# Ordering on the scalar engine between the attention output copies and the high/low split of the attention result

A Trainium2 kernel in raw Bass, reviewed for correctness before it was run.

## The reference

~~~python
import jax, jax.numpy as jnp
from jax import lax
import numpy as np
D_MODEL = 1024
BATCH = 1
SEQ = 1024
DEPTH = 1
GRID_W = 64
CTX_LEN = 256
N_HEADS = 8
N_KV_HEADS = 2
HEAD_DIM = 128
Q_PER_KV = N_HEADS // N_KV_HEADS
ATTN_WIDTH = N_HEADS * HEAD_DIM
KV_WIDTH = N_KV_HEADS * HEAD_DIM
WINDOW = 128
BLOCK = 128
ROPE_THETA = 10000.0
D_RNN = D_MODEL
N_LRU_BLOCKS = 16
LRU_BLOCK = D_RNN // N_LRU_BLOCKS
LRU_C = 8.0
LRU_CONV_W = 4
LRU_CONV_LEFT = 2
N_DIRS = 2
D_FF = 3 * D_MODEL
FFN_CONV_W = 3
N_MOD = 6
EPS = 1e-6
NEG_INF = -1e30
IN_SPLITS = (D_RNN, D_RNN, ATTN_WIDTH, KV_WIDTH, KV_WIDTH, D_MODEL, D_MODEL)
D_IN = sum(IN_SPLITS)
kernel_name = 'hybrid_rglru_swa_convffn_prefix_dit'
def rms_norm(x, w):
    xf = x.astype(jnp.float32)
    y = xf * lax.rsqrt(jnp.mean(xf * xf, axis=-1, keepdims=True) + EPS)
    return (y * w.astype(jnp.float32)).astype(x.dtype)
def modulate(h, shift, scale):
    return h * (1.0 + scale) + shift
def dwconv(x, w, b, left):
    k_w, ch = w.shape
    y = lax.conv_general_dilated(x, w[:, None, :], window_strides=(1,), padding=[(left, k_w - 1 - left)],
                                 dimension_numbers=('NWC', 'WIO', 'NWC'), feature_group_count=ch)
    return y + b
def split_cols(p):
    idx = np.cumsum(IN_SPLITS)[:-1].tolist()
    return jnp.split(p, idx, axis=-1)
def linear_scan(a, b, h0):
    b = b.at[:, 0].add(a[:, 0] * h0)
    def combine(l, r):
        return (l[0] * r[0], r[0] * l[1] + r[1])
    return lax.associative_scan(combine, (a, b), axis=1)[1]
def rglru_dir(xc, w_a, b_a, w_x, b_x, lam, h0):
    bsz, length, ch = xc.shape
    xf = xc.astype(jnp.float32)
    xg = xf.reshape(bsz, length, N_LRU_BLOCKS, LRU_BLOCK)
    r = jax.nn.sigmoid(jnp.einsum('blnc,ncd->blnd', xg, w_a.astype(jnp.float32)).reshape(bsz, length, ch)
                       + b_a.astype(jnp.float32))
    i = jax.nn.sigmoid(jnp.einsum('blnc,ncd->blnd', xg, w_x.astype(jnp.float32)).reshape(bsz, length, ch)
                       + b_x.astype(jnp.float32))
    log_a = -LRU_C * r * jax.nn.softplus(-lam.astype(jnp.float32))
    a = jnp.exp(log_a)
    b = jnp.sqrt(-jnp.expm1(2.0 * log_a)) * (i * xf)
    return linear_scan(a, b, h0)
def rglru_states(xr, conv_w, conv_b, w_a, b_a, w_x, b_x, lam, h0_f, h0_b):
    xc = dwconv(xr, conv_w, conv_b, LRU_CONV_LEFT)
    h_f = rglru_dir(xc, w_a[0], b_a[0], w_x[0], b_x[0], lam[0], h0_f)
    h_b = jnp.flip(rglru_dir(jnp.flip(xc, axis=1), w_a[1], b_a[1], w_x[1], b_x[1], lam[1], h0_b), axis=1)
    return h_f, h_b
def rglru_output(h_f, h_b, gate, dtype):
    return ((h_f + h_b) * jax.nn.gelu(gate.astype(jnp.float32))).astype(dtype)
def axial_rope_tables(length):
    rows = length // GRID_W
    row = jnp.repeat(jnp.arange(rows), GRID_W)
    col = jnp.tile(jnp.arange(GRID_W), rows)
    half = HEAD_DIM // 2
    inv = ROPE_THETA ** (-jnp.arange(0, half, 2, dtype=jnp.float32) / half)
    ang = jnp.stack([row[:, None] * inv, col[:, None] * inv], axis=1)
    return jnp.cos(ang), jnp.sin(ang)
def apply_rope(x, cos, sin):
    bsz, length, heads, _ = x.shape
    xr = x.astype(jnp.float32).reshape(bsz, length, heads, 2, 2, HEAD_DIM // 4)
    x1, x2 = xr[..., 0, :], xr[..., 1, :]
    cs, sn = cos[None, :, None], sin[None, :, None]
    out = jnp.stack([x1 * cs - x2 * sn, x2 * cs + x1 * sn], axis=-2)
    return out.reshape(bsz, length, heads, HEAD_DIM)
def windowed_attention(q, k, v, kc, vc, sink):
    bsz, length = q.shape[:2]
    nb = length // BLOCK
    qb = (q * HEAD_DIM ** -0.5).reshape(bsz, nb, BLOCK, N_KV_HEADS, Q_PER_KV, HEAD_DIM)
    def neighbours(t):
        tb = t.reshape(bsz, nb, BLOCK, N_KV_HEADS, HEAD_DIM)
        tp = jnp.pad(tb, ((0, 0), (1, 1), (0, 0), (0, 0), (0, 0)))
        return jnp.concatenate([tp[:, :-2], tp[:, 1:-1], tp[:, 2:]], axis=2)
    kw, vw = neighbours(k), neighbours(v)
    s_loc = jnp.einsum('bnqkgd,bnjkd->bnkgqj', qb, kw)
    blk = jnp.arange(nb)[:, None, None]
    qpos = blk * BLOCK + jnp.arange(BLOCK)[None, :, None]
    kpos = (blk - 1) * BLOCK + jnp.arange(3 * BLOCK)[None, None, :]
    valid = (jnp.abs(kpos - qpos) <= WINDOW) & (kpos >= 0) & (kpos < length)
    s_loc = jnp.where(valid[None, :, None, None], s_loc, NEG_INF)
    s_ctx = jnp.einsum('bnqkgd,bckd->bnkgqc', qb, kc)
    sink_l = sink.astype(jnp.float32).reshape(1, 1, N_KV_HEADS, Q_PER_KV, 1)
    m = jnp.maximum(jnp.maximum(s_loc.max(-1), s_ctx.max(-1)), sink_l)
    p_loc = jnp.exp(s_loc - m[..., None])
    p_ctx = jnp.exp(s_ctx - m[..., None])
    denom = p_loc.sum(-1) + p_ctx.sum(-1) + jnp.exp(sink_l - m)
    o = jnp.einsum('bnkgqj,bnjkd->bnkgqd', p_loc, vw) + jnp.einsum('bnkgqc,bckd->bnkgqd', p_ctx, vc)
    o = o / denom[..., None]
    return o.transpose(0, 1, 4, 2, 3, 5).reshape(bsz, length, ATTN_WIDTH)
def context_attention(qc, kc, vc, sink):
    bsz, clen = qc.shape[:2]
    q = (qc * HEAD_DIM ** -0.5).reshape(bsz, clen, N_KV_HEADS, Q_PER_KV, HEAD_DIM)
    s = jnp.einsum('bqkgd,bckd->bkgqc', q, kc)
    sink_l = sink.astype(jnp.float32).reshape(1, N_KV_HEADS, Q_PER_KV, 1)
    m = jnp.maximum(s.max(-1), sink_l)
    p = jnp.exp(s - m[..., None])
    denom = p.sum(-1) + jnp.exp(sink_l - m)
    o = jnp.einsum('bkgqc,bckd->bkgqd', p, vc) / denom[..., None]
    return o.transpose(0, 3, 1, 2, 4).reshape(bsz, clen, ATTN_WIDTH)
def merge_branches(y_rnn, y_attn, g_rnn, g_attn, w_o_rnn, w_o_attn, w_out):
    y = jax.nn.sigmoid(g_rnn) * (y_rnn @ w_o_rnn) + jax.nn.sigmoid(g_attn) * (y_attn @ w_o_attn)
    return y @ w_out
def conv_ffn(h, w_up, conv_w, conv_b, w_down):
    u = dwconv(h @ w_up, conv_w, conv_b, FFN_CONV_W // 2)
    a, v = jnp.split(u, 2, axis=-1)
    return (jax.nn.gelu(a) * v) @ w_down
def setup_inputs(seed: int = 0) -> dict:
    key = jax.random.key(seed)
    ks = jax.random.split(key, 32)
    def nrm(k, shape, scale):
        return jax.random.normal(k, shape, jnp.float32) * scale
    u = jax.random.uniform(ks[14], (DEPTH, N_DIRS, D_RNN), jnp.float32, 0.9, 0.999)
    a0 = u ** (1.0 / LRU_C)
    return {
        'x': nrm(ks[0], (BATCH, SEQ, D_MODEL), 1.0),
        'c': nrm(ks[1], (BATCH, D_MODEL), 1.0),
        'ctx': nrm(ks[2], (BATCH, CTX_LEN, D_MODEL), 1.0),
        'c_ctx': nrm(ks[3], (D_MODEL,), 1.0),
        'w_mod': nrm(ks[4], (DEPTH, D_MODEL, N_MOD * D_MODEL), 0.5 * D_MODEL ** -0.5),
        'b_mod': nrm(ks[5], (DEPTH, N_MOD * D_MODEL), 0.02),
        'norm1_w': 1.0 + nrm(ks[6], (DEPTH, D_MODEL), 0.02),
        'w_in': nrm(ks[7], (DEPTH, D_MODEL, D_IN), D_MODEL ** -0.5),
        'lru_conv_w': nrm(ks[8], (DEPTH, LRU_CONV_W, D_RNN), LRU_CONV_W ** -0.5),
        'lru_conv_b': nrm(ks[9], (DEPTH, D_RNN), 0.02),
        'gate_a_w': nrm(ks[10], (DEPTH, N_DIRS, N_LRU_BLOCKS, LRU_BLOCK, LRU_BLOCK), LRU_BLOCK ** -0.5),
        'gate_a_b': nrm(ks[11], (DEPTH, N_DIRS, D_RNN), 0.02),
        'gate_x_w': nrm(ks[12], (DEPTH, N_DIRS, N_LRU_BLOCKS, LRU_BLOCK, LRU_BLOCK), LRU_BLOCK ** -0.5),
        'gate_x_b': nrm(ks[13], (DEPTH, N_DIRS, D_RNN), 0.02),
        'lru_lambda': jnp.log(a0) - jnp.log1p(-a0),
        'sink_logit': nrm(ks[15], (DEPTH, N_HEADS), 0.5),
        'w_o_rnn': nrm(ks[16], (DEPTH, D_RNN, D_MODEL), D_RNN ** -0.5),
        'w_o_attn': nrm(ks[17], (DEPTH, ATTN_WIDTH, D_MODEL), ATTN_WIDTH ** -0.5),
        'w_out': nrm(ks[18], (DEPTH, D_MODEL, D_MODEL), D_MODEL ** -0.5),
        'norm2_w': 1.0 + nrm(ks[19], (DEPTH, D_MODEL), 0.02),
        'w_up': nrm(ks[20], (DEPTH, D_MODEL, 2 * D_FF), D_MODEL ** -0.5),
        'ffn_conv_w': nrm(ks[21], (DEPTH, FFN_CONV_W, 2 * D_FF), FFN_CONV_W ** -0.5),
        'ffn_conv_b': nrm(ks[22], (DEPTH, 2 * D_FF), 0.02),
        'w_down': nrm(ks[23], (DEPTH, D_FF, D_MODEL), D_FF ** -0.5),
        'final_norm_w': 1.0 + nrm(ks[24], (D_MODEL,), 0.02),
    }
def reference(x, c, ctx, c_ctx, w_mod, b_mod, norm1_w, w_in, lru_conv_w, lru_conv_b, gate_a_w, gate_a_b,
              gate_x_w, gate_x_b, lru_lambda, sink_logit, w_o_rnn, w_o_attn, w_out, norm2_w, w_up,
              ffn_conv_w, ffn_conv_b, w_down, final_norm_w):
    bsz, length, _ = x.shape
    cos, sin = axial_rope_tables(length)
    silu_c = jax.nn.silu(c)
    silu_cc = jax.nn.silu(c_ctx)
    for l in range(DEPTH):
        last = l == DEPTH - 1
        mod_x = (silu_c @ w_mod[l] + b_mod[l])[:, None, :]
        mod_c = (silu_cc @ w_mod[l] + b_mod[l])[None, None, :]
        sh1, sc1, g1, sh2, sc2, g2 = jnp.split(mod_x, N_MOD, axis=-1)
        csh1, csc1, cg1, csh2, csc2, cg2 = jnp.split(mod_c, N_MOD, axis=-1)
        hx = modulate(rms_norm(x, norm1_w[l]), sh1, sc1)
        hc = modulate(rms_norm(ctx, norm1_w[l]), csh1, csc1)
        rx, rgx, qx, kx, vx, gax, gbx = split_cols(hx @ w_in[l])
        rc, rgc, qc, kc, vc, gac, gbc = split_cols(hc @ w_in[l])
        lru = (lru_conv_w[l], lru_conv_b[l], gate_a_w[l], gate_a_b[l], gate_x_w[l], gate_x_b[l], lru_lambda[l])
        zeros = jnp.zeros((bsz, D_RNN), jnp.float32)
        hf_c, hb_c = rglru_states(rc, *lru, zeros, zeros)
        hf_x, hb_x = rglru_states(rx, *lru, hf_c[:, -1], hb_c[:, 0])
        y_rx = rglru_output(hf_x, hb_x, rgx, x.dtype)
        kc_h = kc.reshape(bsz, CTX_LEN, N_KV_HEADS, HEAD_DIM).astype(jnp.float32)
        vc_h = vc.reshape(bsz, CTX_LEN, N_KV_HEADS, HEAD_DIM).astype(jnp.float32)
        q_lat = apply_rope(qx.reshape(bsz, length, N_HEADS, HEAD_DIM), cos, sin)
        k_lat = apply_rope(kx.reshape(bsz, length, N_KV_HEADS, HEAD_DIM), cos, sin)
        v_lat = vx.reshape(bsz, length, N_KV_HEADS, HEAD_DIM).astype(jnp.float32)
        y_ax = windowed_attention(q_lat, k_lat, v_lat, kc_h, vc_h, sink_logit[l]).astype(x.dtype)
        x = x + g1 * merge_branches(y_rx, y_ax, gax, gbx, w_o_rnn[l], w_o_attn[l], w_out[l])
        hx2 = modulate(rms_norm(x, norm2_w[l]), sh2, sc2)
        x = x + g2 * conv_ffn(hx2, w_up[l], ffn_conv_w[l], ffn_conv_b[l], w_down[l])
        if not last:
            y_rc = rglru_output(hf_c, hb_c, rgc, ctx.dtype)
            qc_h = qc.reshape(bsz, CTX_LEN, N_HEADS, HEAD_DIM).astype(jnp.float32)
            y_ac = context_attention(qc_h, kc_h, vc_h, sink_logit[l]).astype(ctx.dtype)
            ctx = ctx + cg1 * merge_branches(y_rc, y_ac, gac, gbc, w_o_rnn[l], w_o_attn[l], w_out[l])
            hc2 = modulate(rms_norm(ctx, norm2_w[l]), csh2, csc2)
            ctx = ctx + cg2 * conv_ffn(hc2, w_up[l], ffn_conv_w[l], ffn_conv_b[l], w_down[l])
    return rms_norm(x, final_norm_w)
_drawn_inputs = setup_inputs
def setup_inputs(seed=0):
    import zlib
    import numpy as np
    out = dict(_drawn_inputs(seed))
    spreads = {}
    factors = {'ctx': 2.918,
     'norm1_w': 6.571,
     'gate_a_b': 21.744,
     'gate_x_b': 8.0,
     'sink_logit': 8.0,
     'norm2_w': 8.0,
     'ffn_conv_b': 8.0,
     'final_norm_w': 8.028}
    for name, (base, spread) in spreads.items():
        noise = np.random.default_rng([zlib.crc32(name.encode()), seed]).standard_normal(out[name].shape)
        drawn = base * np.exp(spread * noise) if base else spread * noise
        out[name] = __import__('jax').numpy.asarray(drawn.astype(out[name].dtype))
    for name, factor in factors.items():
        out[name] = (out[name] * factor).astype(out[name].dtype)
    return out
~~~

## The kernel before

This version failed with a data race:

~~~text
RaceCondition: Single-core race (core 0)
READ(yq_134) without proper synchronization with prior op WRITE(yq_134) which is Activation instruction #422, but this READ is only synchronized with Activation instructions through #421.
Prior Instruction I-7483 : ACT Activation wait:S[o_full]>=16 out=[dt.float32@yq_134_set+4992:[[8192, 128], [1024, 4], [1, 128]]] in=[dt.float32@acc1_set+512:[[1024, 128], [1, 512]], 0, 1, 0] func=ActivationFunctionType.Copy  update:S[o_read]++1
Current Instruction I-7488 : ACT Activation out=[dt.float32r@y_hi_128_set+4096:[[8192, 128], [1, 1024]]] in=[dt.float32@yq_134_set+4096:[[8192, 128], [1, 1024]], 0, 1, 0] func=ActivationFunctionType.Copy  update:S[z_hi_s]++1
~~~

Parts that the change does not touch are left out, as marked.

~~~python
import numpy as np
import concourse.bass as bass
from concourse import mybir
from contextlib import ExitStack
P = 128
D_MODEL, SEQ, CTX = 1024, 1024, 256
GRID_W, N_HEADS, HEAD_DIM, N_KV = 64, 8, 128, 2
Q_PER_KV = N_HEADS // N_KV
KV_WIDTH = N_KV * HEAD_DIM
D_FF = 3 * D_MODEL
LRU_BLOCK, LRU_C, N_MOD = 64, 8.0, 6
EPS, NEG = 1e-6, -1e30
ROPE_THETA = 10000.0
KC = D_MODEL // P
XT = SEQ // P
TT = XT + CTX // P
ALL = CTX + SEQ
HALF = 512
FC = D_FF // P
GRP = 3
NG = FC // GRP
REST = (N_MOD - 2) * D_MODEL
COL_R, COL_RG, COL_Q = 0, D_MODEL, 2 * D_MODEL
COL_K = 3 * D_MODEL
COL_V = COL_K + KV_WIDTH
COL_GA = COL_V + KV_WIDTH
COL_GB = COL_GA + D_MODEL
C_C, C_CCTX, C_N1, C_BMOD, C_LCW, C_LCB = 0, 8, 16, 24, 72, 104
C_GAB, C_GXB, C_LAM, C_N2, C_FN, C_FCB = 112, 128, 144, 160, 168, 176
C_FCW = 224
N_COL = C_FCW + 3 * 2 * FC
W_RC, W_K, W_V = 0, 8, 10
W_S1, W_S2, W_Q, W_S4, W_S5, W_S6 = 12, 28, 44, 52, 68, 76
A_RC, A_K, A_V = 0, 8, 12
A_S1, A_S2, A_Q, A_S4, A_S5, A_S6 = 15, 31, 47, 55, 71, 79
A_ST2, A_UP0 = 79, 80
PER_G = 2 * GRP + KC
PER_2 = 2 * PER_G
A_ST3 = A_UP0 + NG * PER_G
def rope_tables():
# ... lines 41 to 43 left out
    col = np.tile(np.arange(GRID_W), SEQ // GRID_W).astype(np.float32)
# ... lines 45 to 57 left out
def build(nc, D, out):
    f32, f32r = mybir.dt.float32, mybir.dt.float32r
    ALU, ACT, AX = mybir.AluOpType, mybir.ActivationFunctionType, mybir.AxisListType
    ds = bass.ds
    mult, add, sub = ALU.mult, ALU.add, ALU.subtract
    SCALE = float(HEAD_DIM) ** -0.5
    CONST = 16512
    RING = CONST + 6144
    HX = RING + 6 * 4096
    B = HX + 65536
# ... lines 68 to 108 left out
    NXB = 6
# ... lines 110 to 117 left out
    NWM = 4
# ... lines 119 to 122 left out
    ks = sb("ks", B + 4096, [P, SEQ])
    kout = [sb(f"kout{s}", B + 8192 + 5120 * s, [P, ALL]) for s in range(N_KV)]
    vout = sb("vout", B + 18432, [P, TT, KV_WIDTH])
    cosA = sb("cosA", B + 28672, [P, SEQ])
# ... lines 127 to 130 left out
    Y = sb("Y", B, [P, KC, SEQ])
# ... lines 132 to 146 left out
    yq = sb("yq", B, [P, N_HEADS, SEQ])
    khi = sb("khi", B + 32768, [P, N_KV, ALL], f32r)
    klo = sb("klo", B + 43008, [P, N_KV, ALL], f32r)
    vf = sb("vf", B + 53248, [P, TT, KV_WIDTH])
    vc_hi = sb("vc_hi", B + 63488, [P, CTX // P, KV_WIDTH], f32r)
    vc_lo = sb("vc_lo", B + 65536, [P, CTX // P, KV_WIDTH], f32r)
    vl_hi = sb("vl_hi", B + 67584, [P, 3, P], f32r)
    vl_lo = sb("vl_lo", B + 69120, [P, 3, P], f32r)
    kff = sb("kff", B + 70656, [P, N_KV, ALL])
    cosQ = sb("cosQ", B + 80896, [P, SEQ])
    sinQ = sb("sinQ", B + 84992, [P, SEQ])
# ... lines 158 to 161 left out
    NKB = 5
# ... lines 163 to 177 left out
    xT_d = nc.dram_tensor("xT_scratch", [KC, P, SEQ], f32).ap()
    k_d = nc.dram_tensor("k_scratch", [N_KV, P, ALL], f32).ap()
    v_d = nc.dram_tensor("v_scratch", [P, TT, KV_WIDTH], f32).ap()
    t1_d = nc.dram_tensor("t1_scratch", [KC, P, SEQ], f32).ap()
    ctx = ExitStack()
    with ctx:
        acc = [ctx.enter_context(nc.psum_tensor(f"acc{s}", [P, SEQ], f32)) for s in range(2)]
        gp = ctx.enter_context(nc.psum_tensor("gp", [P, 4 * HALF], f32))
# ... lines 186 to 192 left out
        kv_loaded rope_loaded k_hi_s k_lo_s vc_s qv_s s_full s_masked s_max s_neg s_exp s_es s_rden s_norm
        pt_full pt_hi_s pt_lo_s o_full o_read m_prod m_done4 mg_hi mg_lo x1_done sqx_done ssx_done st_full st_root
        st_rstd n2_a n2_hi n2_tmp n2_lo z_hi_s z_lo_s merged q_s v_s
        f_centre f_conv f_gelu f_prod f_hi f_lo passed_sp passed_pool x2_done fin_done o_T o_copied dve_link kf_load""".split()
        S = {n: ctx.enter_context(nc.semaphore(n)) for n in names}
        x_loaded = [ctx.enter_context(nc.semaphore(f"x_loaded{s}")) for s in range(NXB)]
        wm_loaded = [ctx.enter_context(nc.semaphore(f"wm_loaded{s}")) for s in range(NWM)]
        wr_loaded = [ctx.enter_context(nc.semaphore(f"wr_loaded{s}")) for s in range(2)]
        w_loaded = [ctx.enter_context(nc.semaphore(f"w_loaded{s}")) for s in range(2)]
        xT_stored = [ctx.enter_context(nc.semaphore(f"xT_stored{s}")) for s in range(2)]
        acc_read = [ctx.enter_context(nc.semaphore(f"acc_read{s}")) for s in range(2)]
        k_swap = [ctx.enter_context(nc.semaphore(f"k_swap{s}")) for s in range(2)]
        t1_stored = [ctx.enter_context(nc.semaphore(f"t1_stored{s}")) for s in range(2)]
        t1_loaded = [ctx.enter_context(nc.semaphore(f"t1_loaded{s}")) for s in range(2)]
        xr_loaded = [ctx.enter_context(nc.semaphore(f"xr_loaded{s}")) for s in range(2)]
        out_stored = [ctx.enter_context(nc.semaphore(f"out_stored{s}")) for s in range(2)]
# ... lines 209 to 220 left out
        def units(eng, step, finish):
# ... lines 222 to 224 left out
            step(1, 1, 3, (1, 0, 2))
            with eng.Fori(2, XT - 1) as n:
                step(n, 0, 2 * n, (n - 1, 1, 2 * n - 1))
                step(n, 1, 2 * n + 1, (n, 0, 2 * n))
            last = XT - 1
            step(last, 0, 2 * last, (last - 1, 1, 2 * last - 1))
            step(last, 1, 2 * last + 1, (last, 0, 2 * last))
            finish(last, 1, 2 * last + 1)
        def is_edge(n):
            return isinstance(n, int) and n in (0, XT - 1)
        def block_base(n, u):
            if not isinstance(n, int) or 0 < n < XT - 1:
                return 5 * u - 2
            return 4 * u if n == 0 else 5 * (2 * n) - 2 + 4 * (u - 2 * n)
        block = ctx.enter_context(nc.Block())
        @block.sync
        def _(sp):
# ... lines 242 to 351 left out
            for s in range(2):
                load_w(col(w_in, COL_GB, s), W_S4 + 2 * s)
                load_w(col(w_oa, 0, s), W_S4 + 2 * s + 1)
                if s == 0:
                    sp.wait_ge(S["o_read"], N_KV * XT)
                    for e in range(2):
                        sp.wait_ge(t1_stored[e], 16 * KC // 2)
# ... lines 359 to 393 left out
            load_down(NG - 1, tail + PER_G)
            for t in range(XT):
                slot_read(sp, A_ST3 + 1 + t)
                sp.dma_start(out[0, P * t:P * (t + 1), :], otile[t % 2][:, :]).then_inc(out_stored[t % 2], 16)
            for e in range(2):
                sp.wait_ge(out_stored[e], 16 * XT // 2)
        @block.gpsimd
        def _(pool):
# ... lines 402 to 483 left out
            def split_values(n, kh, u):
                if not isinstance(u, int) or u > 0:
                    wait(pool, S["o_full"], u)
                edge = isinstance(n, int) and n in (0, XT - 1)
                t, lo, nl = (2 + (0 if n == 0 else n - 1), 1, 2) if edge else (n + 1, 0, 3)
                v = vf[:, t:t + nl, P * kh:P * (kh + 1)] if isinstance(t, int) else vf[:, ds(t, nl), P * kh:P * (kh + 1)]
# ... lines 490 to 493 left out
            def norm_probs(n, kh, u):
                edge = isinstance(n, int) and n in (0, XT - 1)
                wait(pool, S["s_rden"], 2 * u + 2)
                for h in range(Q_PER_KV):
# ... lines 498 to 542 left out
        def _(pe):
# ... lines 544 to 593 left out
            pe.wait_ge(S["modrow_copied"], 1)
            pe.wait_ge(S["xT_copied"], XT)
            for j in range(2 * KC):
                last = nc.tensor.transpose(acc[0][:, 2 * j:2 * j + 2], mrow[0:2, P * j:P * (j + 1)], ident[0:2, 0:2])
# ... lines 598 to 600 left out
            for n in range(KC):
# ... lines 602 to 604 left out
                half(A_RC + n, W_RC + n, 0, hc_hi, hc_lo, width=CTX, paced="hx_lo_c" if n == 0 else None)\
                    .then_inc(S["acc_full"], 1)
            for kh in range(N_KV):
                product(A_K + 2 * kh, W_K + kh, hx_hi, hx_lo, paced="hx_lo_x" if kh == 0 else None)
                slot_free(A_K + 2 * kh + 1)
# ... lines 610 to 697 left out
            def weigh(n, kh, u):
                nb = 4 if is_edge(n) else 5
                pe.wait_ge(S["v_s"], 2 * u + 2)
                if not (isinstance(u, int) and u < 2):
                    pe.wait_ge(S["o_read"], u - 1)
                o = acc[1][:, HALF * kh:HALF * (kh + 1)]
                base = block_base(n, u)
# ... lines 705 to 727 left out
            units(pe, attention, lambda n, kh, u: ([flip(n, kh, u, j) for j in range(NKB)], weigh(n, kh, u)))
            pe.wait_ge(S["o_read"], N_KV * XT)
            product(A_S4, W_S4, hx_hi, hx_lo)
            product(A_S4 + 1, W_S4 + 1, y_hi, y_lo, paced="z_lo_s")
# ... lines 732 to 763 left out
            statistics(A_ST3, 2 * KC)
            for t in range(XT):
                a = A_ST3 + 1 + t
                slot_free(a)
# ... lines 768 to 773 left out
        def _(act):
# ... lines 775 to 792 left out
                    act.wait_ge(S["sq_done"], t)
                act_of(squares0[:, :], xtile[t % NXB][:, :], ACT.Square, accum_out=ss[:, t:t + 1]).then_inc(S["sq_done"], 1)
                act.wait_ge(S["sq_done"], t + 1)
                act_of(rms[:, t:t + 1], ss[:, t:t + 1], ACT.Sqrt, scale=1.0 / D_MODEL, bias=epsc[:, 0:1]).then_inc(S["rms_done"], 1)
                if t >= 3:
                    copy_raw(t - 1)
            copy_raw(TT - 1)
            act.wait_ge(S["modrow_done"], KC)
            act_of(mrow[0:2, :], gp[0:2, :], ACT.Copy).then_inc(S["modrow_copied"], 1)
            act.wait_ge(S["xnT_copied"], TT)
            act.wait_ge(S["mod_ready"], 4)
            for k in range(KC):
                act_of(hc_hi[:, k, :], xnT[:, k, 0:CTX], ACT.Identity, scale=mod_c[:, 0, k:k + 1],
                       bias=mod_c[:, 1, k:k + 1]).then_inc(S["hx_hi_c"], 1)
            act.wait_ge(S["xn_T"], TT)
            for s in range(2):
                act.wait_ge(xT_stored[s], 16 * XT // 2)
            for k in range(KC):
                act_of(hx_hi[:, k, :], xnT[:, k, CTX:], ACT.Identity, scale=mod_x[:, 0, k:k + 1],
                       bias=mod_x[:, 1, k:k + 1]).then_inc(S["hx_hi_x"], 1)
            def lcw(t, c):
                return pcol[:, C_LCW + KC * t + c:C_LCW + KC * t + c + 1] if isinstance(c, int) else \
                    pcol[:, ds(c + (C_LCW + KC * t), 1)]
            def colat(tile, base, c):
                return tile[:, base + c:base + c + 1] if isinstance(c, int) else tile[:, ds(c + base, 1)]
            for n in range(KC):
                full(act, A_RC + n)
                act_of(xc_ctx[:, n, :], acc[n % 2][:, 0:CTX], ACT.Identity, scale=lcw(2, n),
                       bias=pcol[:, C_LCB + n:C_LCB + n + 1]).then_inc(S["ctx_centre"], 1)
            act.wait_ge(S["rope_loaded"], 32)
            for kh in range(N_KV):
                full(act, A_K + 2 * kh)
                if kh:
                    act.wait_ge(S["k_rope"], 3)
                act_of(kf[:, :], acc[0][:, :], ACT.Copy).then_inc(acc_read[0], 1)
                slot_read(act, A_K + 2 * kh)
                for q in range(4):
                    act.dma_start(ks[32 * q:32 * q + 32, :], kf[32 * (q ^ 1):32 * (q ^ 1) + 32, :]).then_inc(k_swap[kh], 16)
                full(act, A_K + 2 * kh + 1)
                act_of(kout[kh][:, 0:CTX], acc[1][:, 0:CTX], ACT.Copy).then_inc(acc_read[1], 1)
                act.wait_ge(S["k_rope"], 3 * kh + 3)
                slot_read(act, A_K + 2 * kh + 1)
                act.dma_start(k_d[kh], kout[kh][:, :]).then_inc(S["ksv_stored"], 16)
            for j in range(3):
                full(act, A_V + j)
                nt = min(4, TT - 4 * j)
                act_of(vout[:, 4 * j:4 * j + nt, :], acc[(A_V + j) % 2][:, 0:KV_WIDTH * nt].rearrange("p (t n) -> p t n", t=nt),
                       ACT.Copy).then_inc(acc_read[(A_V + j) % 2], 1)
            slot_read(act, A_V + 1)
            slot_read(act, A_V + 2)
            act.dma_start(v_d, vout[:, :, :]).then_inc(S["ksv_stored"], 16)
            def centre(c):
                if isinstance(c, int) and c == 0:
                    act.wait_ge(S["rest_acc"], KC)
                    act.wait_ge(acc_read[1], 7 + 0)
                    act.wait_ge(acc_read[0], 7 + 0)
                else:
                    act.wait_ge(S["ix_done"], 2 * c)
                    act.wait_ge(S["xc_lo"], c)
                if isinstance(c, int):
                    src = xc_ctx[:, c, :]
                else:
                    src = xc_ctx[:, ds(c, 1), :].rearrange("p o n -> p (o n)")
                act_of(xc[:, 0:CTX], src, ACT.Copy).then_inc(S["xc_centre"], 1)
                full(act, A_S1, 2, c)
                act_of(xc[:, CTX:], acc[1][:, :], ACT.Identity, scale=lcw(2, c), bias=colat(pcol, C_LCB, c))\
                    .then_inc(S["xc_centre"], 1)
            def gate_sigmoid(c, q):
                d, is_r = q % 2, q // 2
                act.wait_ge(S["gate_full"], 4 * c + q + 1)
                if not (isinstance(c, int) and c == 0):
                    act.wait_ge(S["m_done" if is_r else "b_done"], 2 * c - 1 + d)
                dst, base = (sr[d], C_GAB) if is_r else (si[d], C_GXB)
                act_of(dst[:, :], gp[:, 0:ALL], ACT.Sigmoid, bias=colat(pcol, base + KC * d, c)).then_inc(S["gate_read"], 1)
            def decays(c):
                if not (isinstance(c, int) and c == 0):
                    act.wait_ge(S["y_done"], 2 * c)
                for d in range(2):
                    act.wait_ge(S["gate_read"], 4 * c + 3 + d)
                    act_of(aa[d][:, :], sr[d][:, :], ACT.Exp, scale=colat(decay[:, 0, :], KC * d, c)).then_inc(S["ex_done"], 1)
                    act.wait_ge(S["ex_done"], 2 * c + d + 1)
                    act_of(sr[d][:, :], sr[d][:, :], ACT.Tanh, scale=colat(decay[:, 1, :], KC * d, c)).then_inc(S["th_done"], 1)
            def roots(c):
                for d in range(2):
                    act.wait_ge(S["m_done"], 2 * c + d + 1)
                    act_of(qq[d][:, :], qq[d][:, :], ACT.Sqrt).then_inc(S["root_done"], 1)
            def gelu(c):
                full(act, A_S1 + 1, 2, c)
                dst = Y[:, c, :] if isinstance(c, int) else Y[:, ds(c, 1), :].rearrange("p o n -> p (o n)")
                act_of(dst, acc[0][:, :], ACT.Gelu_apprx_tanh).then_inc(acc_read[0], 1)
            centre(0)
            act.wait_ge(S["ksv_stored"], 48)
            act.wait_ge(S["rest_sum"], 1)
            gelu(0)
            def chunk_step(i):
                gate_sigmoid(i - 1, 0)
                gate_sigmoid(i - 1, 1)
                centre(i)
                gate_sigmoid(i - 1, 2)
                gate_sigmoid(i - 1, 3)
                gelu(i)
                decays(i - 1)
                roots(i - 1)
            chunk_step(1)
            with act.Fori(2, KC) as i:
                chunk_step(i)
            for q in range(4):
                gate_sigmoid(KC - 1, q)
            decays(KC - 1)
            roots(KC - 1)
            def high(dst, src, sem, c):
                act_of(dst[:, c, :], src[:, c, :], ACT.Copy).then_inc(S[sem], 1)
            def merge_gate(a0, m, s, before):
                full(act, a0, 2, m)
                if before is not None:
                    act.wait_ge(*before)
                act_of(sg[s][:, :], acc[1][:, :], ACT.Sigmoid).then_inc(acc_read[1], 1)
            act.wait_ge(S["y_done"], 2 * KC)
            for c in range(KC):
                high(y_hi, Y, "y_hi_s", c)
            def store_t1(m, s):
                slot_read(act, A_S2 + 1, 2, m)
                act.dma_start(t1_d[m] if isinstance(m, int) else
                              t1_d.rearrange("k p n -> p k n")[:, ds(m, 1), :].rearrange("p o n -> p (o n)"),
                              t1[s][:, :]).then_inc(t1_stored[s], 16)
            for s in range(2):
                merge_gate(A_S2, s, s, None)
                store_t1(s, s)
            with act.Fori(1, KC // 2) as i:
                for s in range(2):
                    merge_gate(A_S2, 2 * i + s, s, (acc_read[0], (A_S2 + 1) // 2 + 2 * i + s - 1))
                    store_t1(2 * i + s, s)
            def query_pair(i):
                for s in range(2):
                    full(act, A_Q + s, 2, i)
                    if not (isinstance(i, int) and i == 0 and s == 0):
                        act.wait_ge(S["q_rope"], 2 * i + s)
                    e = (A_Q + s) % 2
                    act_of(qf[:, :], acc[e][:, :], ACT.Copy).then_inc(acc_read[e], 1)
                    slot_read(act, A_Q + s, 2, i)
                    for q in range(4):
                        act.dma_start(qs[32 * q:32 * q + 32, :], qf[32 * (q ^ 1):32 * (q ^ 1) + 32, :])\
                            .then_inc(S["q_swap"], 16)
            query_pair(0)
            with act.Fori(1, KC // 2) as i:
                query_pair(i)
            act.wait_ge(S["kf_load"], 16)
            act_of(khi[:, :, :], kff[:, :, :], ACT.Copy).then_inc(S["k_hi_s"], 1)
            def exp_head(n, kh, u, h):
                edge = is_edge(n)
                act.wait_ge(S["s_neg"], 4 * u + h + 1)
                if not (isinstance(u, int) and u < 2):
                    act.wait_ge(S["o_full"], u - 1)
                if isinstance(u, int) and u == 0 and h == 0:
                    act.wait_ge(S["q_rope"], N_HEADS)
                c0 = 1024 * (h % 2) + (256 if edge else 128)
                act_of(prob[kh][:, h, P if edge else 0:], gp[:, c0:1024 * (h % 2) + 768], ACT.Exp, scale=SCALE,
                       bias=negm[:, kh, h:h + 1], accum_out=rsum[:, kh, h:h + 1]).then_inc(S["s_exp"], 1)
            def high_block(n, kh, u, j):
                if j >= (4 if is_edge(n) else 5):
                    return
                par = j % 2 if is_edge(n) else (kh * 5 + j) % 2
                kb = j + 1 if is_edge(n) else j
                act.wait_ge(S["pt_full"], block_base(n, u) + j + 1)
                if not (isinstance(u, int) and u == 0):
                    act.wait_ge(S["o_full"], u)
                else:
                    act.wait_ge(S["k_lo_s"], 1)
                act_of(pt_hi[:, kb, :], acc[0][:, HALF * par:HALF * (par + 1)], ACT.Copy).then_inc(S["pt_hi_s"], 1)
            def sink_exp(n, kh, u):
                act.wait_ge(S["s_es"], 2 * u + 1)
                act_of(esink[:, kh, :], esink[:, kh, :], ACT.Exp).then_inc(S["s_es"], 1)
            def out_block(n, kh, u):
                act.wait_ge(S["o_full"], u + 1)
                cols = slice(P * n, P * n + P) if isinstance(n, int) else ds(n * P, P)
                act_of(yq[:, Q_PER_KV * kh:Q_PER_KV * (kh + 1), cols],
                       acc[1][:, HALF * kh:HALF * (kh + 1)].rearrange("p (h n) -> p h n", h=Q_PER_KV), ACT.Copy)\
                    .then_inc(S["o_read"], 1)
            def attention(n, kh, u, before):
                exp_head(n, kh, u, 0)
                exp_head(n, kh, u, 1)
                if before:
                    high_block(*before, 0)
                    high_block(*before, 1)
                exp_head(n, kh, u, 2)
                if before:
                    high_block(*before, 2)
                    high_block(*before, 3)
                exp_head(n, kh, u, 3)
                if before:
                    high_block(*before, 4)
                sink_exp(n, kh, u)
                if before:
                    out_block(*before)
            units(act, attention, lambda n, kh, u: ([high_block(n, kh, u, j) for j in range(NKB)], out_block(n, kh, u)))
            for c in range(KC):
                high(y_hi, yq, "z_hi_s", c)
            for s in range(2):
                merge_gate(A_S4, s, s, None)
            with act.Fori(1, KC // 2) as i:
                for s in range(2):
                    merge_gate(A_S4, 2 * i + s, s, (S["merged"], 2 * i + s - 1))
            full(act, A_S4 + 14)
            for c in range(KC):
                act.wait_ge(S["merged"], c + 1)
                high(hx_hi, yq, "mg_hi", c)
            def square(m, a0, base):
                slot_read(act, a0 + m)
                if m or base:
                    act.wait_ge(S["ssx_done"], base + m)
                act_of(sqb[:, :], yq[:, m, :], ACT.Square).then_inc(S["sqx_done"], 1)
            for m in range(KC):
                square(m, A_S5, 0)
            full(act, A_ST2)
            act_of(nrm[1][:, :], acc[A_ST2 % 2][:, :], ACT.Sqrt, scale=1.0 / D_MODEL, bias=epsc[:, 0:1])\
                .then_inc(acc_read[A_ST2 % 2], 1)
            for c in range(KC):
                act.wait_ge(S["n2_a"], c + 1)
                act_of(y_hi[:, c, :], nrm[c % 2][:, :], ACT.Identity, bias=rest[:, 1, c:c + 1]).then_inc(S["n2_hi"], 1)
            def fcol(base, g, j):
                return colat(pcol, base + j, GRP * g)
            def gated(g, j, a0, i=0, after=None):
                p = GRP * g + j
                full(act, a0, PER_2, i)
                if not (isinstance(g, int) and g == 0):
                    act.wait_ge(S["f_lo"], p - GRP + 1)
                act_of(ca[j][:, :], acc[0][:, :], ACT.Identity, scale=fcol(C_FCW + 2 * FC, g, j), bias=fcol(C_FCB, g, j))\
                    .then_inc(S["f_centre"], 1)
                slot_read(act, a0, PER_2, i)
                act_of(ca[j][:, :], ca[j][:, :], ACT.Gelu_apprx_tanh).then_inc(S["f_gelu"], 1)
                full(act, a0 + 1, PER_2, i)
                act_of(cv[j][:, :], acc[1][:, :], ACT.Identity, scale=fcol(C_FCW + 2 * FC + FC, g, j),
                       bias=fcol(C_FCB + FC, g, j)).then_inc(S["f_centre"], 1)
                act.wait_ge(S["f_prod"], p + 1)
                if after is not None:
                    full(act, *after)
                act_of(g_hi[e_of(g)][:, j, :], ca[j][:, :], ACT.Copy).then_inc(S["f_hi"], 1)
            def e_of(g):
                return parity[0]
            parity = [0]
            def group(g, e, j0, i=0, after=None):
                parity[0] = e
                for j in range(GRP):
                    gated(g, j, A_UP0 + j0 + 2 * j, i, after)
            group(0, 0, 0)
            with act.Fori(0, NG // 2 - 1) as i:
                group(2 * i + 1, 1, 2 * GRP, i, (A_UP0 + 4 * GRP + KC - 1 - PER_G, PER_2, i))
                group(2 * i + 2, 0, 2 * GRP + PER_G, i, (A_UP0 + 4 * GRP + KC - 1, PER_2, i))
            tail = 2 * GRP + PER_2 * (NG // 2 - 1)
            group(NG - 1, 1, tail, 0, (A_UP0 + tail - 1, 0, 0))
            for m in range(KC):
                square(m, A_UP0 + tail + PER_G, KC)
            full(act, A_ST3)
            act_of(rms3[:, :], acc[A_ST3 % 2][:, :], ACT.Sqrt, scale=1.0 / D_MODEL, bias=epsc[:, 0:1])\
                .then_inc(acc_read[A_ST3 % 2], 1)
            for t in range(XT):
                a = A_ST3 + 1 + t
                full(act, a)
                if t >= 2:
                    act.wait_ge(out_stored[t % 2], 16 * (t // 2))
                act_of(otile[t % 2][:, :], acc[a % 2][:, :], ACT.Copy).then_inc(acc_read[a % 2], 1)
        @block.vector
        def _(dve):
            v = nc.vector
            links = [0]
            def link(ins):
                links[0] += 1
                ins.then_inc(S["dve_link"], 1)
                dve.wait_ge(S["dve_link"], links[0])
            def colat(tile, base, c):
                return tile[:, base + c:base + c + 1] if isinstance(c, int) else tile[:, ds(c + base, 1)]
            def chunk(tile, c, c0=0, c1=None):
                c1 = tile.shape[-1] if c1 is None else c1
                return tile[:, c, c0:c1] if isinstance(c, int) else tile[:, ds(c, 1), c0:c1].rearrange("p o n -> p (o n)")
            dve.wait_ge(S["par_T"], 1)
            v.tensor_copy(pcol[:, 0:112], acc[0][:, 0:112]).then_inc(S["par_col"], 1)
            v.tensor_copy(pcol[:, 352:368], acc[0][:, 112:128]).then_inc(S["par_col"], 1)
            v.tensor_copy(pcol[:, 112:224], acc[0][:, 128:240]).then_inc(S["par_col"], 1)
            v.tensor_copy(pcol[:, 224:352], acc[0][:, 256:384]).then_inc(S["par_col"], 1)
            dve.wait_ge(S["par_col"], 4)
            lam = pcol[:, C_LAM:C_LAM + 2 * KC]
            link(v.tensor_scalar(lru[:, 7, :], lam, -1.0, None, mult))
            v.tensor_tensor(lru[:, 0, :], lam, lru[:, 7, :], ALU.max).then_inc(S["lru_e"], 1)
            dve.wait_ge(S["c_sig"], 1)
            for j in range(2):
                v.tensor_tensor(silu2[:, :, j], pcol[:, KC * j:KC * (j + 1)], sgm2[:, KC * j:KC * (j + 1)], mult)\
                    .then_inc(S["silu_ready"], 1)
            v.tensor_scalar(nsink[:, :], sink[:, :], -1.0, None, mult).then_inc(S["lru_w"], 1)
            dve.wait_ge(S["lru_e"], 2)
            link(v.tensor_scalar(lru[:, 2, :], lru[:, 1, :], 2.0, None, add))
            link(v.reciprocal(lru[:, 3, :], lru[:, 2, :]))
            link(v.tensor_tensor(lru[:, 2, :], lru[:, 1, :], lru[:, 3, :], mult))
            link(v.tensor_tensor(lru[:, 3, :], lru[:, 2, :], lru[:, 2, :], mult))
            link(v.tensor_scalar(lru[:, 4, :], lru[:, 3, :], 1.0 / 19, None, mult))
            for o in (17, 15, 13, 11, 9, 7, 5, 3):
                link(v.scalar_tensor_tensor(out=lru[:, 4, :], in0=lru[:, 4, :], scalar=1.0 / o, in1=lru[:, 3, :],
                                            op0=add, op1=mult))
            link(v.scalar_tensor_tensor(out=lru[:, 5, :], in0=lru[:, 4, :], scalar=1.0, in1=lru[:, 2, :], op0=add, op1=mult))
            link(v.tensor_scalar(lru[:, 6, :], lru[:, 7, :], 0.0, None, ALU.max))
            link(v.scalar_tensor_tensor(out=lru[:, 4, :], in0=lru[:, 5, :], scalar=2.0, in1=lru[:, 6, :], op0=mult, op1=add))
            link(v.tensor_scalar(decay[:, 0, :], lru[:, 4, :], -LRU_C, None, mult))
            link(v.tensor_scalar(decay[:, 1, :], lru[:, 4, :], LRU_C, None, mult))
            def copy_normed(t):
                dve.wait_ge(S["xn_T"], t + 1)
                v.tensor_copy(xnT[:, :, P * t:P * (t + 1)], acc[1][:, :].rearrange("p (k n) -> p k n", k=KC))\
                    .then_inc(S["xnT_copied"], 1)
            for t in range(TT):
                dve.wait_ge(S["rms_done"], t + 1)
                link(v.reciprocal(rstd0[:, t:t + 1], rms[:, t:t + 1]))
                if t >= 2:
                    dve.wait_ge(S["xn_T"], t - 1)
                v.tensor_scalar(xn[t % 2][:, :], xtile[t % NXB][:, :], rstd0[:, t:t + 1], None, mult).then_inc(S["xn_done"], 1)
                if t >= 1:
                    copy_normed(t - 1)
            copy_normed(TT - 1)
            dve.wait_ge(S["modT_done"], 1)
            modT = acc[0][:, 0:4 * KC].rearrange("p (j e) -> p j e", e=2)
            for e, dst in ((0, mod_x), (1, mod_c)):
                v.tensor_tensor(dst[:, 1, :], modT[:, 0:KC, e], pcol[:, C_BMOD:C_BMOD + KC], add).then_inc(S["mod_ready"], 1)
                link(v.tensor_tensor(dst[:, 0, :], modT[:, KC:2 * KC, e], pcol[:, C_BMOD + KC:C_BMOD + 2 * KC], add))
            for dst in (mod_x, mod_c):
                v.scalar_tensor_tensor(out=dst[:, 0, :], in0=dst[:, 0, :], scalar=1.0, in1=pcol[:, C_N1:C_N1 + KC],
                                       op0=add, op1=mult).then_inc(S["mod_ready"], 1)
            dve.wait_ge(S["mod_ready"], 4)
            def modulated(mods, dst_lo, k, c0, w, hi, hi_sem, lo_sem, last_sem):
                link(v.tensor_scalar(mtmp[k % 2][:, 0:w], xnT[:, k, c0:c0 + w], mods[:, 0, k:k + 1], mods[:, 1, k:k + 1],
                                     mult, add))
                dve.wait_ge(S[hi_sem], k + 1)
                v.tensor_tensor(dst_lo[:, k, :], mtmp[k % 2][:, 0:w], hi[:, k, :], sub).then_inc(S[lo_sem], 1)
                dve.wait_ge(S[lo_sem], k + 1)
            for k in range(KC):
                modulated(mod_c, hc_lo, k, 0, CTX, hc_hi, "hx_hi_c", "hx_lo_c", None)
            for k in range(KC):
                modulated(mod_x, hx_lo, k, CTX, SEQ, hx_hi, "hx_hi_x", "hx_lo_x", None)
            def taps(dst, off, src, n, w_at, last_sem, lk):
                for j, sh in ((0, -2), (1, -1), (3, 1)):
                    a, b = max(0, -sh), n - max(0, sh)
                    ins = v.scalar_tensor_tensor(out=dst(off + a, off + b), in0=src[:, a + sh:b + sh], scalar=w_at(j),
                                                 in1=dst(off + a, off + b), op0=mult, op1=add)
                    if j == 3:
                        ins.then_inc(last_sem, 1)
                    else:
                        lk(ins, j)
            for n in range(KC):
                dve.wait_ge(S["ctx_centre"], n + 1)
                taps(lambda a, b: xc_ctx[:, n, a:b], 0, acc[n % 2][:, :], CTX,
                     lambda j: pcol[:, C_LCW + KC * j + n:C_LCW + KC * j + n + 1], acc_read[n % 2], lambda ins, j: link(ins))
            def add_rest(k):
                dve.wait_ge(wr_loaded[k % 2], 16 * (k // 2 + 1))
                if k == 0:
                    v.tensor_scalar(racc[:, :], wrest[0][:, :], silu2[:, 0, 0:1], None, mult).then_inc(S["rest_acc"], 1)
                else:
                    dve.wait_ge(S["rest_acc"], k)
                    v.scalar_tensor_tensor(out=racc[:, :], in0=wrest[k % 2][:, :], scalar=silu2[:, k, 0:1], in1=racc[:, :],
                                           op0=mult, op1=add).then_inc(S["rest_acc"], 1)
            def rotate_key(kh):
                slot_read(dve, A_K + 2 * kh)
                kx = kout[kh][:, CTX:]
                v.tensor_tensor(kx, kf[:, :], cosA[:, :], mult).then_inc(S["k_rope"], 1)
                dve.wait_ge(k_swap[kh], 64)
                v.tensor_tensor(ks[:, :], ks[:, :], sinA[:, :], mult).then_inc(S["k_rope"], 1)
                dve.wait_ge(S["k_rope"], 3 * kh + 2)
                v.tensor_tensor(kx, kx, ks[:, :], add).then_inc(S["k_rope"], 1)
            for k in range(3):
                add_rest(k)
            dve.wait_ge(S["rope_loaded"], 32)
            rotate_key(0)
            for k in range(3, 6):
                add_rest(k)
            rotate_key(1)
            for k in range(6, 8):
                add_rest(k)
            def convolve(c):
                dve.wait_ge(S["xc_centre"], 2 * c + 2)
                def in_order(ins, j):
                    ins.then_inc(S["xc_ready"], 1)
                    dve.wait_ge(S["xc_ready"], 2 * c + (1 if j == 0 else 2))
                taps(lambda a, b: xc[:, a:b], CTX, acc[1][:, :], SEQ,
                     lambda j: colat(pcol, C_LCW + KC * j, c), acc_read[1], in_order)
                dve.wait_ge(S["xc_hi"], c + 1)
                v.tensor_tensor(xcl[:, :], xc[:, :], xch[:, :], sub).then_inc(S["xc_lo"], 1)
            def recur(c):
                for d in range(2):
                    dve.wait_ge(S["sq2_done"], 2 * c + d + 1)
                    dve.wait_ge(S["th_done"], 2 * c + d + 1)
                    v.scalar_tensor_tensor(out=qq[d][:, :], in0=qq[d][:, :], scalar=1.0, in1=sr[d][:, :], op0=add, op1=mult)\
                        .then_inc(S["m_done"], 1)
                for d in range(2):
                    dve.wait_ge(S["root_done"], 2 * c + d + 1)
                    dve.wait_ge(S["ix_done"], 2 * c + d + 1)
                    v.tensor_tensor(qq[d][:, :], qq[d][:, :], si[d][:, :], mult).then_inc(S["b_done"], 1)
# ... lines 1184 to 1378 left out
_INS = ["x", "c", "ctx", "c_ctx", "w_mod", "b_mod", "norm1_w", "w_in", "lru_conv_w", "lru_conv_b", "gate_a_w", "gate_a_b",
        "gate_x_w", "gate_x_b", "lru_lambda", "sink_logit", "w_o_rnn", "w_o_attn", "w_out", "norm2_w", "w_up", "ffn_conv_w",
        "ffn_conv_b", "w_down", "final_norm_w"]
def kernel(**inputs):
# ... lines 1383 to 1388 left out
    dram = {n: nc.dram_tensor(f"in_{n}", a.shape, mybir.dt.from_np(a.dtype), kind="ExternalInput").ap() for n, a in arrays.items()}
    out = nc.dram_tensor("out_x", (1, SEQ, D_MODEL), mybir.dt.float32, kind="ExternalOutput").ap()
# ... lines 1391 to 1394 left out
~~~

## The change

Attention leaves its output in `yq`, one block per unit, copied out of PSUM by the scalar engine in `out_block`. The output projection then needs `yq` as a high part in `y_hi` and a residue in `y_lo`, so the scalar engine rounds each row of `yq` into `y_hi`. The change makes the scalar engine wait until all sixteen output copies have completed, counted by `o_read`, before it starts that rounding.

~~~diff
--- before.py
+++ after.py
@@ -984,8 +984,9 @@
                 sink_exp(n, kh, u)
                 if before:
                     out_block(*before)
             units(act, attention, lambda n, kh, u: ([high_block(n, kh, u, j) for j in range(NKB)], out_block(n, kh, u)))
+            act.wait_ge(S["o_read"], N_KV * XT)
             for c in range(KC):
                 high(y_hi, yq, "z_hi_s", c)
             for s in range(2):
                 merge_gate(A_S4, s, s, None)
~~~

## The check

The check is the build for the chip, then a run in the instruction-level simulator with its race detector on. The run must end, and the outputs must be finite and agree with the reference within bounds. The ways it can end:

A. it passes
B. a data race: two accesses to the same memory (SBUF, PSUM or DRAM) that nothing orders, a PSUM bank conflict among them
C. a semaphore race: a wait that different increments can meet, or an increment or clear that is not ordered with a wait and can change what the wait sees
D. deadlock or hang: instructions wait on each other for ever, whether the build finds the cycle, the simulator stops, or the run times out
E. NaN or inf turns up in an output or on the way
F. wrong values: finite, but they differ from the reference by more than the check allows
G. a read of memory that was never written or still holds another tile's data, or an access out of bounds
H. the build refuses the kernel: no space, an operand or instruction that the hardware rules do not allow, or a check of the builder such as low-precision accumulation
I. the chip stops the program with an error

## The review, before the run

**The reported pair.** The write is the last `out_block` (`wait:S[o_full]>=16`). Its element offset 4992 is 4·1024 + 896, so head 4, block 7, unit 15. The read is `high(y_hi, yq, "z_hi_s", 4)` at element offset 4096. Both run on the scalar engine, and program order did not count as completion. The Trainium skill's page "VectorE: DVE Perf Modes" says the same of a close read-after-write on one engine: a semaphore or equivalent is needed. Rows 0–3 were not flagged because unit 14 wrote their last blocks, and the report says the reader was synchronised through #421.

**Count of `o_read`.** Every unit runs `out_block` once, as `before` of the next step or in `finish`. Blocks 0 and 1 give 4 units, `Fori(2, XT - 1)` gives 5·2 = 10, and the last block gives 2, which makes 16. `N_KV * XT` is 2·8 = 16. In the code shown, only `out_block` increments the semaphore, and each increment sits on the copy itself. The wait therefore means that all sixteen copies are complete.

**Deadlock.** The wait follows `finish`, so all sixteen increments are already issued on the same queue. The last depends only on `o_full`, which the tensor engine reaches without needing `z_hi_s`. `o_read` at 16 is already awaited by the tensor engine and SP, and no new cycle arises.

**`y_hi` as a destination.** Its offset is not shown. It may overlay `khi`, `klo`, `vf` and `vc_hi` at B+32768..65536. Unit 15's `out_block` waits `o_full` 16, so the last `weigh` is done with K and V. `weigh` waits `v_s` at 2u+2 = 32, so the Pool reads of `vf` are done too. The new wait also covers the scalar engine's own earlier attention writes.

**`y_lo`.** Its producer is not shown. If it waits on `z_hi_s`, it inherits the sixteen copies. The tensor engine takes the pair with `paced="z_lo_s"`.

**PSUM.** `A_S4` is 55, so the gate product goes to `acc[1]`, which `out_block` read. The tensor engine waits `o_read` 16 first. `acc[0]` is reused by product 56. `high_block` read it before `out_block`; the `pt_lo` reader should be behind `weigh`'s waits, which are only partly shown.

**Merge.** `sg[s]` is rewritten after `merged >= m - 1`, so merge m−2 has read it. `hx_hi` is overwritten after `full(act, A_S4 + 14)`, the eighth and last gate product. Each `mg_hi` copy waits `merged >= c + 1`.

**Statistics and norm.** `square` waits for the slot read of its row, and `ssx_done` guards `sqb`. The normalised `y_hi` follows `n2_a`. Reuse of `nrm[1]` depends on vector code not shown.

**FFN.** `ca[j]` is reused after `f_lo`. `cv[j]` is reused after `f_prod`, which the same engine awaited one group earlier. Reuse of `g_hi` is bounded by 85+28i and 99+28i; 113 and 99 are exactly the ends of down groups 1 and 0. The tail value 169 is the end of down group 5. Final squares use 184..191, and `A_ST3` is 192.

**Output.** `otile` waits `16 * (t // 2)` on its own parity semaphore, which is the right count.

**Values, shapes and space.** The change moves no data, allocates nothing and alters no arithmetic. A `wait_ge` on an existing semaphore is an ordinary build.

**Least trust.** The detector stopped at this point, so nothing after it has been checked in this version: the vector and Pool code for `z_lo_s`, `merged`, `mg_lo` and `n2_*`, and the `t1` reload into space attention may have used. A same-engine dependency like this one could remain there. Final values have not been compared either. Every later wait that is visible has the right count.

A 0.62, B 0.22, C 0.03, D 0.03, E 0.02, F 0.05, G 0.01, H 0.01, I 0.01

Forecast: A.

## The result

The version passed the check.

## Why

The two versions differ by one line. The version without it stopped with the race on `yq`, and the version with it passed, so `act.wait_ge(S["o_read"], N_KV * XT)` removed the reported race. The pass found no other fault.

**The reported pair.** The write starts at offset 4992 = 4·1024 + 896, which is head 4, columns 896 to 1023. That is the output copy of block 7, kv head 1, unit 15, and its `wait:S[o_full]>=16` is the `u + 1` of `out_block`. The read is row 4 of `high(y_hi, yq, "z_hi_s", c)`. Both sit on the scalar queue, and the detector did not accept queue order as completion.

Waits on `o_read` were already present: `pe.wait_ge(S["o_read"], N_KV * XT)` and `sp.wait_ge(S["o_read"], N_KV * XT)`. They ordered those two queues behind the copies, but not the scalar queue's own read.

**Why the semaphore is the right one.** `.then_inc(S["o_read"], 1)` is attached to the copy itself. The Trainium skill's page "PSUM — Partial Sum Buffer" says that an increment attached to an engine instruction fires on its completion. Waiting on `o_full` instead would prove that the matmul result exists, not that the copy out of it is complete, and unit 15 had already waited for that in the failing version.

**Why the number is right.** `before` covers units 0 to 2 ahead of the loop (the steps for 0 and 1 fall in lines left out). Five trips of `Fori(2, XT - 1)` with two steps each cover units 3 to 12, the last block covers 13 and 14, and `finish` covers 15. That is 3 + 10 + 2 + 1 = 16 = `N_KV * XT`. By that count, 15 could be met before unit 15's copy completes and would leave the reported pair open, while 17 would never be met (neither was run as a variant of this kernel).

**Why it does not hang.** In scalar code order, all sixteen copies come before the wait and the `z_hi_s` increments after it. On the tensor engine, the last `weigh` comes before `product(A_S4 + 1, W_S4 + 1, y_hi, y_lo, paced="z_lo_s")`. So the tensor engine reaches `o_full` 16 without needing `z_hi_s`. The vector and Pool code that feeds it is not all printed, but the run ended. Putting the wait ahead of `units` would have stopped the copies that feed it (not run).

**Destination and later reuse.** Unit 15's copy waits for `o_full` 16, so the attention matmuls are over before `y_hi` is written. Further on, `high(hx_hi, yq, "mg_hi", c)` waits `merged` at c + 1. In the FFN, the second write of each `g_hi` buffer waits for products 99 and 113, the ends of down groups 0 and 1.

**Not settled.** The failing report names only row 4 because the detector stopped there. Unit 15 writes heads 4 to 7, so by the code rows 5 to 7 had the same dependency. Rows 0 to 3 end with unit 14's copy, and a likely reason they were not flagged is that `o_full` 16 implied the scalar work up to #421. The tensor-engine waits that would prove this are not printed. Whether a wait just before row 4 would do, and whether the missing order would have changed a value, was not run.

## On a chip

The pass shows that the detector found no unordered access and that the values were within bounds in the simulator; it gives no time and no result on silicon. The skill page "ScalarE: Activation LUTs" reports that the chip's `exp` and `sqrt` come from tables that are not fp32-exact. Nothing shown measures the numerical margin on a chip for this kernel.

## The review in hindsight

The forecast was right. The deciding step was to decode offset 4992 into head 4, block 7, unit 15, and then to count the copies: "Blocks 0 and 1 give 4 units, `Fori(2, XT - 1)` gives 5·2 = 10, and the last block gives 2, which makes 16." That showed that the wait covers the missing copy and can be met. The deadlock check closed the other side by noting that the last copy depends only on `o_full`, ahead of anything that needs `z_hi_s`.

The 0.22 left on a second race was fair, because the earlier run had stopped at this point and the vector and Pool code behind it is not printed. The run closed that doubt.

One sentence stops a step short: it says that rows 0 to 3 "were not flagged because unit 14 wrote their last blocks" and cites the report's #421, but not what made the work through #421 count as complete. The likely link is the `o_full` wait on unit 15's copy, which comes after the scalar engine's own `high_block` work had been consumed.

## What to carry to other kernels

A wait on a semaphore directly holds back only the queue that executes it; another queue inherits the order through a later semaphore that the first one feeds. When one engine reads what it wrote itself, check that this engine has a wait that covers its last write, direct or inherited through a later semaphore that is fed behind such a wait, or an explicit drain, even if other engines already wait on the same count. Take the target from a full count of increments, including loop trips and the final step outside the loop, and check that nothing behind the new wait feeds those increments.
